# A change to a kernel

A Trainium2 kernel in raw Bass. Each change is traced through the code before it is run; then its result is given, and at the end why.

## The inputs

From the reference program:

~~~python
D_MODEL = 1024
BATCH = 1
SEQ = 256
DEPTH = 2
BLOCK = 128
EPS = 1e-6
NEG = -1e30
MLA_HEADS = 8
MLA_Q_RANK = 256
MLA_KV_RANK = 128
MLA_NOPE = 64
MLA_ROPE = 32
MLA_V = 64
MLA_WIDTH = MLA_HEADS * MLA_V
ROPE_THETA = 10000.0
SWA_HEADS = 8
SWA_KV_HEADS = 2
SWA_GROUP = SWA_HEADS // SWA_KV_HEADS
SWA_HEAD_DIM = 64
SWA_WINDOW = 128
SWA_WIDTH = SWA_HEADS * SWA_HEAD_DIM
SWA_KV_WIDTH = SWA_KV_HEADS * SWA_HEAD_DIM
DIFF_HEADS = 4
DIFF_HEAD_DIM = 64
DIFF_WIDTH = DIFF_HEADS * 2 * DIFF_HEAD_DIM
REL_BUCKETS = 32
REL_MAX_DIST = 128
REL_HEADS = SWA_HEADS + DIFF_HEADS
N_BRANCH = 3
IN_SPLITS = (MLA_Q_RANK, MLA_KV_RANK, MLA_ROPE, MLA_WIDTH,
             SWA_WIDTH, SWA_KV_WIDTH, SWA_KV_WIDTH, SWA_WIDTH,
             DIFF_WIDTH, DIFF_WIDTH, DIFF_WIDTH, DIFF_WIDTH,
             N_BRANCH * D_MODEL)
IN_COLS = sum(IN_SPLITS)
N_EVEN = (DEPTH + 1) // 2
N_ODD = DEPTH // 2
LRU_WIDTH = D_MODEL // 2
LRU_BLOCKS = 8
LRU_BLOCK = LRU_WIDTH // LRU_BLOCKS
TOP_K = 2
def setup_inputs(seed=0):
    out = dict(first_inputs(seed))
    for name, value in second_inputs(seed + 1).items():
        if name != "x":
            out[name + "_2"] = value
    return out
def setup_inputs(seed=0):
    import zlib
    import numpy as np
    out = dict(_drawn_inputs(seed))
    spreads = {}
    factors = {'g_q': 4.65,
     'sink': 8.0,
     'norm_mix_2': 2.936,
     'norm_ffn_2': 2.77,
     'norm_final_2': 8.11,
     'ev_ga_b_2': 8.0,
     'ev_gx_b_2': 8.0,
     'ev_f_b_2': 15.131,
     'od_gate_b_2': 5.156,
     'od_head_norm_2': 4.667}
    for name, (base, spread) in spreads.items():
        noise = np.random.default_rng([zlib.crc32(name.encode()), seed]).standard_normal(out[name].shape)
        drawn = base * np.exp(spread * noise) if base else spread * noise
        out[name] = __import__('jax').numpy.asarray(drawn.astype(out[name].dtype))
    for name, factor in factors.items():
        out[name] = (out[name] * factor).astype(out[name].dtype)
    return out
~~~

## The kernel

This version passes the check below. Parts that the changes do not touch are left out, as marked.

~~~python
from contextlib import ExitStack
import numpy as np
import concourse.bass as bass
from concourse import mybir
F32 = mybir.dt.float32
F32R = mybir.dt.float32r
I32 = mybir.dt.int32
U32 = mybir.dt.uint32
ALU = mybir.AluOpType
ACT = mybir.ActivationFunctionType
AX_X = mybir.AxisListType.X
P = 128
# ... lines 13 to 44 left out
    before = (j < i)
# ... lines 46 to 53 left out
        self.known, self.counts = known, {}
    def tick(self, sem, *step, by=1):
        self.counts[sem.name] = self.counts.get(sem.name, 0) + by
        self.counts[(sem.name, *step)] = self.counts[sem.name]
        return by
    def when(self, sem, *step):
        return self.known.get((sem.name, *step), 1)
def two_blocks(nc, A, C, out, known):
    _, S, D = A["x"].shape
    L = A["w_in"].shape[0]
    KD, NT = D // P, S // P
    FF = A["ev_ffn_w1_2"].shape[2]
    NE, _, FE = A["od_exp_w1_2"].shape[1:]
    SLOT, RING = 2176, 6
    ticks = Ticks(known)
    tick, when = ticks.tick, ticks.when
    ctx = ExitStack()
    dense = ExitStack()
    def sb(name, *shape, dt=F32, within=ctx):
        t = within.enter_context(nc.sbuf_tensor(name, [P, int(np.prod(shape))], dt))[:, :]
        return split(t, *shape)
    def split(t, *shape):
        if len(shape) == 2:
            return t.rearrange("p (a b) -> p a b", b=shape[1])
        if len(shape) == 3:
            return t.rearrange("p (a b c) -> p a b c", b=shape[1], c=shape[2])
        return t
    def sem(name):
        return ctx.enter_context(nc.semaphore(name))
    x = sb("x", KD, S)
    h = sb("h", KD, S)
# ... lines 85 to 90 stand in the diff
        n = int(np.prod(shape))
# ... lines 92 to 110 left out
    tmp = sb("tmp", 2, S, within=dense)
# ... lines 112 to 124 left out
    before, iota = mean[256], mean[128]
# ... lines 126 to 153 left out
    conv = place(4, S + 3)
    xc, yr = place(4, S), place(4, S)
    qf, kf = place(4, S), place(4, S)
    vf = place(NT, 512)
    rg, ig, ag, ug = place(4, S), place(4, S), place(4, S), place(4, S)
    mixed = place(8, S)
    lru_w = place(2, 4, HEAD)
    taken[0] = 0
    gq, gk, glog = place(4, S), place(4, S), place(4, S)
    gv = place(NT, 1024)
# ... lines 164 to 169 left out
    lr = place(S)
    decay = place(4, 4)
    ERING_FIRST = 8
# ... lines 173 to 177 left out
    hidden = place(4, S)
    silu = place(4, S)
    bank = [ctx.enter_context(nc.psum_tensor(f"bank{i}", [P, 512], F32))[:, :] for i in range(8)]
    vec_at, rows = {}, []
# ... lines 182 to 193 left out
    def vec(name, i, n=1):
        a = vec_at[name] + i
        return vecs[:, a:a + n]
# ... lines 197 to 211 left out
    lru_s, lru_p = few(4), few(4)
# ... lines 213 to 223 left out
    slot_loaded = [sem(f"slot_loaded{i}") for i in range(RING)]
    consts_set, rows_ready = sem("consts_set"), sem("rows_ready")
# ... lines 226 to 231 stand in the diff
        sem("ada_ready"), sem("ada1_ready"), sem("ada1_step"), sem("modsum_ready"), sem("table_ready")
    proj_ready = sem("proj_ready")
    tanh_ready = sem("tanh_ready")
    z_ready, cn_ready, rope_ready = sem("z_ready"), sem("cn_ready"), sem("rope_ready")
    scored, exp_ready, prob_ready = sem("scored"), sem("exp_ready"), sem("prob_ready")
    stat_ready, probT_ready, o_ready = sem("stat_ready"), sem("probT_ready"), sem("o_ready")
    oc_ready, y_ready, yo_ready = sem("oc_ready"), sem("y_ready"), sem("yo_ready")
    lru_act, lru_dve = sem("lru_act"), sem("lru_dve")
    clog_ready, hidden_ready, silu_ready = sem("clog_ready"), sem("hidden_ready"), sem("silu_ready")
# ... lines 241 to 249 left out
    stream = []
    where = {}
    loaded_at = []
    def item(key, src, shape=None, copies=None):
        n = len(stream)
        where[key] = n
        shape = shape or tuple(src.shape[1:])
        assert int(np.prod(shape)) <= SLOT
        at = (n % RING) * SLOT
        tile = split(ring[:, at:at + int(np.prod(shape))], *shape)
        copies = copies(tile) if copies else [(tile, src)]
        stream.append((tile, copies))
        loaded_at.append((loaded_at[n - RING] if n >= RING else 0) + 16 * len(copies))
    def cols(name, l, a, b, k=None):
        w = A[name][l]
        return w.rearrange("(k p) n -> p k n", p=P)[:, :, a:b]
# ... lines 266 to 268 left out
    for l in range(L):
# ... lines 270 to 277 left out
        for key, a, b in edges:
# ... lines 279 to 308 left out
        for b, name in (("a", "w_o_mla"), ("b", "w_o_swa"), ("c", "w_o_diff")):
            for i in range(2):
# ... lines 311 to 333 stand in the diff
        return 1
    def psum(eng, *key):
        eng.wait_ge(psum_ready, when(psum_ready, *key))
        return bank[known.get(("bank", *key), 0)]
# ... lines 338 to 344 left out
    SCALE = {"a": float(HEAD + ROPE) ** -0.5, "b": HEAD ** -0.5, "c": HEAD ** -0.5, "f": HEAD ** -0.5}
# ... lines 346 to 380 left out
    def _(pe):
# ... lines 382 to 384 left out
        def claim(group, key, freed_by, *step):
            n = order[group][turn[group] % 4]
            turn[group] += 1
            if n in busy:
                pe.wait_ge(busy[n][0], busy[n][1])
            busy[n] = (freed_by, when(freed_by, *step))
            ticks.counts[("bank", *key)] = n
            return bank[n]
        def take(*key):
            n = where[key]
            pe.wait_ge(slot_loaded[n % RING], loaded_at[n])
            return stream[n][0]
        def release(*key):
            freed_at[where[key]] = (psum_ready, ticks.counts["psum_ready"])
        def chunk(key, group, freed_by, step, K, left, right, cols=S, rows=P, base=0, fresh=None):
            b = claim(group, key, freed_by, *step)
            for k in range(K):
                if fresh:
                    pe.wait_ge(h_ready, when(h_ready, *fresh, k))
                m = nc.tensor.matmul(b[base:base + rows, 0:cols], left(k), right(k), start=(k == 0), stop=(k == K - 1))
            m.then_inc(psum_ready, wrote(*key))
            return b
        def mean_square(key, n, scale, tile=sq, first=0):
# ... lines 408 to 412 left out
        def project(slot, key, n, freed_by, src=h, K=KD, first=0, fresh=None):
            for m in range(n):
                chunk((*key, first + m), "gemm", freed_by, (*key, first + m), K,
                      lambda k: slot[:, k, P * m:P * m + P], lambda k: src[:, k], fresh=fresh if m == 0 else None)
        def project_tokens(slot, key, width, freed_by, src=h, K=KD, a=0):
            b = claim("gemm", key, freed_by, *key)
            for t in range(NT):
                for k in range(K):
# ... lines 421 to 426 stand in the diff
                b = claim("gemm", ("xT", t, g), x_ready, "in", t, g)
# ... lines 428 to 525 left out
        for l in range(L):
# ... lines 527 to 638 left out
            for i in range(4):
                w = take("out", l, i)
                project(w, ("out", l), 2, yo_ready, first=2 * i)
# ... lines 642 to 659 stand in the diff
                if g == 0:
                    pe.wait_ge(lru_dve, when(lru_dve, "conv", c))
                b = claim("gemm", ("lru", g, c), lru_act, "gate", g, c)
                for half in range(2):
                    r = slice(HEAD * half, HEAD * half + HEAD)
# ... lines 665 to 677 stand in the diff
                if 4 + n in busy:
# ... lines 679 to 745 stand in the diff
            for t in range(NT):
                m = nc.tensor.transpose(b[:, P * t:P * t + P], kstate[:, hd, P * t:P * t + P], ident)
            m.then_inc(psum_ready, wrote("kst", hd))
            pe.wait_ge(gla_act, when(gla_act, "kst", hd))
            o2 = [claim("attn", ("go", hd, e), gla_act, "o", hd, e) for e in range(2)]
            for t in range(NT):
                tok = slice(P * t, P * t + P)
# ... lines 753 to 759 stand in the diff
                                     gscore[:, t], start=True, stop=False, skip_group_check=True)
# ... lines 761 to 793 left out
        for name, src, ready in (("h", h, None), ("x", x, None)):
# ... lines 795 to 810 left out
        UP = [(0, 1), (2, 3)]
# ... lines 812 to 835 left out
        m.then_inc(item_products, tick(item_products, by=max(span(item_products), 1)))
# ... lines 837 to 846 stand in the diff
            def up(blk, w, b):
                for half in range(2):
                    q = nth[w, blk, half]
                    hi, lo = weights(q, 4)
# ... lines 851 to 859 left out
            def down(blk):
                pe.wait_ge(item_vector, at(item_vector, i, "hT", blk))
                for half in range(2):
                    q = nth[2, blk, half]
                    hi, lo = weights(q, 2)
                    for k in range(2):
                        c = 2 * half + k
                        for n in range(2):
                            col = slice(512 * n, 512 * n + 512)
                            m = product(bank[Y[n]], (hT_hi[:, c], hT_lo[:, c]), (hi[:, k, col], lo[:, k, col]),
                                        blk == 0 and c == 0, blk == NBLK - 1 and c == 3)
                    m.then_inc(item_products, tick(item_products, "half", q))
# ... lines 872 to 904 left out
    def _(act):
        def fetch(s, dst, src, **how):
            act.dma_start(dst, src, **how).then_inc(s, tick(s, by=16))
        for dst, ap, n, end in rows:
# ... lines 909 to 922 left out
        for dst, name in ((rot, "rot"), (cos, "cos"), (sin, "sin")):
# ... lines 924 to 931 left out
        nc.scalar.activation(lame, b[:, 0:2 * L], ACT.Exp).then_inc(lame_ready, tick(lame_ready, "lame"))
        act.wait_ge(lines_out, when(lines_out, "all"))
# ... lines 934 to 943 stand in the diff
                .then_inc(root_ready, tick(root_ready, *key))
        def copy_out(key, dst, n=S):
            b = psum(act, *key)
            nc.scalar.activation(dst, b[0:dst.shape[0], 0:n], ACT.Copy).then_inc(proj_ready, tick(proj_ready, *key))
# ... lines 948 to 995 left out
        for l in range(L):
# ... lines 997 to 1048 left out
            for c in range(KD):
# ... lines 1050 to 1052 left out
                nc.scalar.activation(yo[:, c], b[:, 0:S], ACT.Copy, scale=0.5)\
# ... lines 1054 to 1060 stand in the diff
        for g, name in enumerate(("ev_ga_w_2", "ev_gx_w_2")):
            for half in range(2):
# ... lines 1063 to 1083 stand in the diff
                b = psum(act, "lru", g, c)
                nc.scalar.activation((rg, ig)[g][:, c], b[:, 0:S], ACT.Tanh, scale=0.5,
                                     bias=halfb[:, 4 * g + c:4 * g + c + 1]).then_inc(lru_act, tick(lru_act, "gate", g, c))
        act.wait_ge(lru_dve, when(lru_dve, "loga"))
        nc.scalar.activation(ag, rg, ACT.Exp).then_inc(lru_act, tick(lru_act, "a"))
        nc.scalar.activation(ug, rg, ACT.Tanh).then_inc(lru_act, tick(lru_act, "tanh"))
        act.wait_ge(lru_dve, when(lru_dve, "gelu_arg"))
        nc.scalar.activation(conv[:, :, 0:S], conv[:, :, 0:S], ACT.Tanh, scale=float(np.sqrt(2.0 / np.pi)))\
# ... lines 1092 to 1121 stand in the diff
            nc.scalar.activation(glog[:, c], b[:, 0:S], ACT.Identity, bias=vec("od_gate_b_2", c))\
                .then_inc(gla_act, tick(gla_act, "glog", c))
        act.wait_ge(gla_dve, when(gla_dve, "abs"))
        nc.scalar.activation(kintra, kintra, ACT.Exp, scale=-1.0).then_inc(gla_act, tick(gla_act, "exp"))
        act.wait_ge(gla_dve, when(gla_dve, "one"))
        nc.scalar.activation(kintra, kintra, ACT.Ln).then_inc(gla_act, tick(gla_act, "ln"))
        for hd in range(4):
# ... lines 1129 to 1132 left out
            nc.scalar.activation(decay[:, hd], glog[:, hd, 63:256:64], ACT.Exp).then_inc(gla_act, tick(gla_act, "decay", hd))
            for n in range(CHUNKS):
# ... lines 1135 to 1148 stand in the diff
                    .then_inc(sq_ready, tick(sq_ready, "gla", hd, e))
                nc.scalar.activation(go[:, 2 * hd + e], b[:, 0:S], ACT.Copy).then_inc(gla_act, tick(gla_act, "o", hd, e))
# ... lines 1151 to 1157 left out
        for name, dst in (("h", h_tok), ("x", acc)):
# ... lines 1159 to 1172 left out
        m.then_inc(item_scalar, tick(item_scalar, by=max(span(item_scalar), 1)))
# ... lines 1174 to 1215 left out
        nc.scalar.activation(ssum, ssum, ACT.Sqrt, scale=1.0 / D, bias=eps).then_inc(last_scalar, tick(last_scalar, "root"))
    @block.vector
    def _(dve):
        V = nc.vector
        def link(m):
            m.then_inc(dve_step, tick(dve_step))
            dve.wait_ge(dve_step, ticks.counts["dve_step"])
        def bank_of(*key):
            return bank[known.get(("bank", *key), 0)]
# ... lines 1225 to 1349 left out
        for l in range(L):
# ... lines 1351 to 1409 left out
                m = V.scalar_tensor_tensor(yo[:, c], yo[:, c], gpost[:, c:c + 1], r, ALU.mult, ALU.mult)
# ... lines 1411 to 1426 stand in the diff
            .then_inc(clog_ready, tick(clog_ready, "flog"))
        dve.wait_ge(clog_ready, when(clog_ready, "flog"))
        V.scalar_tensor_tensor(tmp[0:8, 0], clog[0:8, 2], -1.0, clog[0:8, 2], ALU.mult, ALU.max).then_inc(clog_ready, tick(clog_ready, "abs"))
        V.scalar_tensor_tensor(lru_p, vec("ev_lambda_2", 0, 4), -1.0, vec("ev_lambda_2", 0, 4), ALU.mult, ALU.max)\
            .then_inc(lru_dve, tick(lru_dve, "lam_abs"))
# ... lines 1432 to 1438 stand in the diff
                m = V.scalar_tensor_tensor(xc[:, c], conv[:, c, j:j + S], vec("ev_conv_w_2", 4 * j + c), xc[:, c],
                                           ALU.mult, ALU.add)
# ... lines 1441 to 1448 stand in the diff
        link(V.tensor_tensor(lru_s, lru_s, lru_p, ALU.mult))
# ... lines 1450 to 1461 left out
        link(V.tensor_tensor_scan(clog[0:8, 2], rstd[0:8, 1], tmp[0:8, 1], 0.0, ALU.mult, ALU.add))
# ... lines 1463 to 1468 stand in the diff
        m.then_inc(lru_dve, tick(lru_dve, "loga"))
        dve.wait_ge(lru_act, when(lru_act, "gate", 1, 3))
# ... lines 1471 to 1483 left out
        dve.wait_ge(lru_act, when(lru_act, "gelu"))
        link(V.scalar_tensor_tensor(yr, conv[:, :, 0:S], 1.0, yr, ALU.add, ALU.mult))
# ... lines 1486 to 1511 stand in the diff
        V.tensor_scalar(kintra, kintra, 1.0, None, ALU.add).then_inc(gla_dve, tick(gla_dve, "one"))
# ... lines 1513 to 1516 left out
        for hd in range(4):
# ... lines 1518 to 1520 left out
        for hd in range(4):
            dve.wait_ge(gla_act, when(gla_act, "es", hd))
            V.scalar_tensor_tensor(qdec[:, hd], gq[:, hd], float(P) ** -0.5, qdec[:, hd], ALU.mult, ALU.mult)
# ... lines 1524 to 1529 stand in the diff
                    b = psum(dve, "gs", hd, n // 2)
                    V.tensor_tensor(gscore[:, n // 2], b[:, 0:P], chunkmask, ALU.mult)\
# ... lines 1532 to 1537 stand in the diff
                if n == 0:
                    m = V.tensor_copy(gstate[:, hd], b[:, 0:S])
                else:
                    dve.wait_ge(gstate_ready, when(gstate_ready, hd, n - 1))
                    m = V.scalar_tensor_tensor(gstate[:, hd], gstate[:, hd], decay[:, hd, n:n + 1], b[:, 0:S],
# ... lines 1543 to 1548 stand in the diff
                c = 2 * hd + e
# ... lines 1550 to 1620 left out
        m.then_inc(item_vector, tick(item_vector, by=max(span(item_vector), 1)))
# ... lines 1622 to 1698 left out
    def _(sp):
# ... lines 1700 to 1703 left out
        def load(e, q):
            w, blk, half = halves[q]
            dst = ring_slot(q)
            if w == 2:
                src, dst = w2[e, 2 * blk + half], split(dst, 2, D)
            else:
                src, dst = w13[w][e, half][:, :, BLK * blk:BLK * blk + BLK], split(dst, 4, BLK)
            sp.dma_start(dst, src).then_inc(expert_loaded[q % ERING], 16)
        sp.wait_ge(loaded_rows, when(loaded_rows, "all"))
        for n, (_, copies) in enumerate(stream):
            if n >= RING:
# ... lines 1715 to 1725 stand in the diff
            load(0, q)
# ... lines 1727 to 1754 left out
def kernel(**inputs):
# ... lines 1756 to 1759 left out
    known = {}
    for _ in range(3):
        nc = bacc.Bacc("TRN2", target_bir_lowering=False, num_devices=1)
        A = {n: nc.dram_tensor(f"in_{n}", a.shape, mybir.dt.from_np(a.dtype), kind="ExternalInput").ap()
             for n, a in arrays.items()}
        C = {n: nc.dram_tensor(f"const_{n}", a.shape, F32, kind="ExternalInput").ap() for n, a in constants.items()}
        out = nc.dram_tensor("out", arrays["x"].shape, F32, kind="ExternalOutput").ap()
        known = two_blocks(nc, A, C, out, known)
# ... lines 1768 to 1770 left out
~~~

## The check

Each version is built for the chip and then run in the instruction-level simulator with its race detector on. The run must end, and the outputs must be finite and agree with the reference within bounds. A version can fail by a data race, a semaphore race, a deadlock, NaN or inf, wrong values, a read of memory that it has not written, or a refusal by the build. The simulator fills memory that was never written with NaN and refuses most reads of bytes that still belong to an earlier tile. The race detector takes semaphore waits and drains, with what follows from them, as order. Queue order serves between TensorE's matmuls and transposes, except in the row-tile case below; on another engine it does not order a compute instruction's write after an earlier compute instruction's read, whatever the distance. It also counts as data races, when nothing orders them, two engines on one PSUM bank and 32-partition quadrant, reads included; two matmuls from different row tiles of one tiling mode into one bank and quadrant; and two Pool instructions in which different Q7 cores both read or both write the same 16 partitions, the cores being counted from each operand's start partition. A wait on an engine's compute instruction covers its earlier compute instructions. Most reads of SBUF or PSUM bytes last written under another tensor's name are refused, padding included.

## Change 1, to the kernel above

~~~diff
--- before.py
+++ after.py
@@ -85,6 +85,13 @@
     BLK = 512
     EHALF, ERING = KD * BLK // 2, 14
     POOL = EHALF * ERING
+    PIECE, PIECES = KD * P, 4
+    with ExitStack() as over:
+        sb("below_hidden", 4096, within=over)
+        hidden_hi, hidden_lo = (sb("hidden_" + n, 4, S, dt=F32R, within=over) for n in ("hi", "lo"))
+        sb("below_pieces", 10240, within=over)
+        piece_hi, piece_lo = (sb("piece_" + n, PIECES, PIECE, dt=F32R, within=over) for n in ("hi", "lo"))
+        left_hi, left_lo = (sb("left_" + n, KD, S, dt=F32R, within=over) for n in ("hi", "lo"))
     pool = ctx.enter_context(nc.sbuf_tensor("pool", [P, POOL], F32))[:, :]
     taken = [0]
     def place(*shape):
@@ -226,6 +233,8 @@
     psum_ready = sem("psum_ready")
     act_step, dve_step = sem("act_step"), sem("dve_step")
     x_ready, h_ready, sq_ready, rstd_ready = sem("x_ready"), sem("h_ready"), sem("sq_ready"), sem("rstd_ready")
+    left_hi_ready, left_ready = sem("left_hi_ready"), sem("left_ready")
+    piece_hi_ready, piece_ready = sem("piece_hi_ready"), sem("piece_ready")
     lame_ready, root_ready = sem("lame_ready"), sem("root_ready")
     vecs_ready, mod_ready, const_ready = sem("vecs_ready"), sem("mod_ready"), sem("const_ready")
     ada_ready, ada1_ready, ada1_step, modsum_ready, table_ready = \
@@ -311,23 +320,42 @@
                 item(("wo" + b, l, i), cols(name, l, 512 * i, 512 * i + 512))
         for i in range(4):
             item(("out", l, i), cols("w_out", l, 256 * i, 256 * i + 256))
-    for key, a, b in (("xr", 0, 256), ("xr1", 256, 512), ("yr", 512, 768), ("yr1", 768, 1024), ("qf", 1024, 1280),
-                      ("qf1", 1280, 1536), ("kf", 1536, 1792), ("kf1", 1792, 2048), ("vf", 2048, 2304),
-                      ("vf1", 2304, 2568)):
-        item((key,), cols("ev_w_in_2", 0, a, b))
+    item(("flog",), cols("ev_w_in_2", 0, 2560, 2568))
+    EVEN_IN = [name + "1" * j for name in ("xr", "yr", "qf", "kf", "vf") for j in range(2)]
+    for n, key in enumerate(EVEN_IN):
+        item((key,), cols("ev_w_in_2", 0, 256 * n, 256 * n + 256))
     for i in range(4):
         item(("evout", i), cols("ev_w_out_2", 0, 256 * i, 256 * i + 256))
-    for i in range(FF // 256):
-        item(("f1", i), cols("ev_ffn_w1_2", 0, 256 * i, 256 * i + 256))
-        item(("f3", i), cols("ev_ffn_w3_2", 0, 256 * i, 256 * i + 256))
-        item(("f2", i), A["ev_ffn_w2_2"][0][256 * i:256 * i + 256].rearrange("(k p) n -> p k n", p=P))
-    for key, a, b in (("gq", 0, 256), ("gq1", 256, 512), ("gk", 512, 768), ("gk1", 768, 1024), ("lr", 3072, 3088), ("gv", 1024, 1280),
-                      ("gv1", 1280, 1536), ("gv2", 1536, 1792), ("gv3", 1792, 2048), ("gg", 2048, 2304),
-                      ("gg1", 2304, 2560), ("gg2", 2560, 2816), ("gg3", 2816, 3072)):
-        item((key,), cols("od_w_in_2", 0, a, b))
+    NF = FF // 256
+    for i in range(NF + 1):
+        if i < NF:
+            item(("f1", i), cols("ev_ffn_w1_2", 0, 256 * i, 256 * i + 256))
+            item(("f3", i), cols("ev_ffn_w3_2", 0, 256 * i, 256 * i + 256))
+        if i > 0:
+            item(("f2", i - 1), A["ev_ffn_w2_2"][0][256 * i - 256:256 * i].rearrange("(k p) n -> p k n", p=P))
+    ODD_IN = ["gq", "gq1", "gk", "gk1", "gv", "gv1", "gv2", "gv3", "gg", "gg1", "gg2", "gg3"]
+    for n, key in enumerate(ODD_IN):
+        if key == "gv":
+            item(("lr",), cols("od_w_in_2", 0, 3072, 3088))
+        item((key,), cols("od_w_in_2", 0, 256 * n, 256 * n + 256))
     for i in range(4):
         item(("odout", i), cols("od_w_out_2", 0, 256 * i, 256 * i + 256))
     item(("router",), cols("od_router_2", 0, 0, NE))
+    pieces = [((key,), j) for key in EVEN_IN for j in range(2)] + [(("evout", i), j) for i in range(4) for j in range(2)]
+    for i in range(NF + 1):
+        if i < NF:
+            pieces += [((w, i), j) for j in range(2) for w in ("f1", "f3")]
+        if i > 0:
+            pieces += [(("f2", i - 1), j) for j in range(2)]
+    pieces += [((key,), j) for key in ODD_IN for j in range(2)]
+    piece_no = {pc: n for n, pc in enumerate(pieces)}
+    piece_used = {}
+    def piece_source(n):
+        key, j = pieces[n]
+        tile = stream[where[key]][0]
+        return tile[:, j] if key[0] == "f2" else tile[:, :, P * j:P * j + P]
+    def piece_tiles(n, *shape):
+        return [split(t[:, n % PIECES], *shape) for t in (piece_hi, piece_lo)]
     written, freed_at = {}, {}
     def wrote(*key):
         tick(psum_ready, *key)
@@ -421,6 +449,39 @@
                     m = nc.tensor.matmul(b[:, t * width:(t + 1) * width], src[:, k, t * P:t * P + P],
                                          slot[:, k, a:a + width], start=(k == 0), stop=(k == K - 1))
             m.then_inc(psum_ready, wrote(*key))
+        def product(b, left, right, first, last):
+            nc.tensor.matmul(b, left[0], right[0], start=first, stop=False, skip_group_check=True)
+            nc.tensor.matmul(b, left[0], right[1], start=False, stop=False, skip_group_check=True)
+            return nc.tensor.matmul(b, left[1], right[0], start=False, stop=last, skip_group_check=True)
+        def take_piece(key, j, *shape):
+            n = piece_no[key, j]
+            pe.wait_ge(piece_ready, when(piece_ready, n))
+            return piece_tiles(n, *shape)
+        def release_piece(key, j):
+            piece_used[piece_no[key, j]] = ticks.counts["psum_ready"]
+        def project_piece(item_key, j, key, freed_by, fresh=None):
+            w = take_piece(item_key, j, KD, P)
+            b = claim("gemm", key, freed_by, *key)
+            for k in range(KD):
+                if fresh:
+                    pe.wait_ge(left_ready, when(left_ready, *fresh, k))
+                m = product(b[:, 0:S], [t[:, k] for t in w], (left_hi[:, k], left_lo[:, k]), k == 0, k == KD - 1)
+            m.then_inc(psum_ready, wrote(*key))
+            release_piece(item_key, j)
+        def project_tokens_pieces(item_key, key, freed_by):
+            for j in range(2):
+                take_piece(item_key, j)
+            n = piece_no[item_key, 0] % PIECES
+            w = [t[:, n:n + 2].rearrange("p j (k n) -> p j k n", k=KD) for t in (piece_hi, piece_lo)]
+            b = claim("gemm", key, freed_by, *key)
+            for t in range(NT):
+                for k in range(KD):
+                    m = product(b[:, t * 256:t * 256 + 256],
+                                [a[:, k, t * P:t * P + P] for a in (left_hi, left_lo)], [a[:, :, k] for a in w],
+                                k == 0, k == KD - 1)
+            m.then_inc(psum_ready, wrote(*key))
+            for j in range(2):
+                release_piece(item_key, j)
         pe.wait_ge(x_in, when(x_in, "ident"))
         for t in range(NT):
             for g in range(2):
@@ -642,18 +703,16 @@
                 release("out", l, i)
             mean_square(("post", l), KD, 1024)
         mean_square(("mix", 0), KD, 1024)
-        for name in ("xr", "yr", "qf", "kf", "vf"):
-            for j in range(2):
-                w = take(name + "1" * j)
-                if name == "vf":
-                    project_tokens(w, ("vf", j), 256, proj_ready)
-                else:
-                    project(w, (name,), 2, proj_ready, first=2 * j,
-                            fresh=("mix", 0) if (name, j) == ("xr", 0) else None)
-                if name == "vf" and j == 1:
-                    chunk(("flog",), "gemm", clog_ready, ("flog",), KD, lambda k: w[:, k, 256:264],
-                          lambda k: h[:, k], rows=8)
-                release(name + "1" * j)
+        w = take("flog")
+        chunk(("flog",), "gemm", clog_ready, ("flog",), KD, lambda k: w[:, k], lambda k: h[:, k], rows=8,
+              fresh=("mix", 0))
+        release("flog")
+        for n, name in enumerate(("xr", "yr", "qf", "kf")):
+            for c in range(4):
+                project_piece((name + "1" * (c // 2),), c % 2, (name, c), proj_ready,
+                              fresh=("mix", 0) if n == c == 0 else None)
+        for j in range(2):
+            project_tokens_pieces(("vf" + "1" * j,), ("vf", j), proj_ready)
         pe.wait_ge(loaded_block2, when(loaded_block2, "all"))
         for g in range(2):
             for c in range(4):
@@ -665,13 +724,8 @@
                     m = nc.tensor.matmul(b[r, 0:S], lru_w[r, g, c], xc[r, c], start=True, stop=True)
                 m.then_inc(psum_ready, wrote("lru", g, c))
         run_units(FOX, lambda n: None)
-        for c in range(4):
-            pe.wait_ge(lru_dve, when(lru_dve, "mixed", c))
-            pe.wait_ge(o_ready, when(o_ready, "f", 0, 2 * c + 1))
-        for i in range(4):
-            w = take("evout", i)
-            project(w, ("evout",), 2, x_ready, first=2 * i, src=mixed)
-            release("evout", i)
+        for c in range(KD):
+            project_piece(("evout", c // 2), c % 2, ("evout", c), x_ready, fresh=("mixed",) if c == 0 else None)
         mean_square(("ffn", 0), KD, 1024)
         def clear_sums():
             for n in range(4):
@@ -679,67 +733,54 @@
                     pe.wait_ge(*busy.pop(4 + n))
                 nc.tensor.matmul(bank[4 + n], zeros_sb[:, 0:P], zeros_sb, start=True, stop=False,
                                  skip_group_check=True)
-        def down(w, hd, j, last=False):
-            for m_ in range(KD):
-                m = nc.tensor.matmul(bank[4 + m_ // 2][:, S * (m_ % 2):S * (m_ % 2) + S], w[:, j, P * m_:P * m_ + P],
-                                     hd, start=False, stop=last, skip_group_check=True)
+        def down(i, j, last):
+            w = take_piece(("f2", i), j)
+            n = (2 * i + j) % 4
+            for c in range(KD):
+                m = product(bank[4 + c // 2][:, S * (c % 2):S * (c % 2) + S], [t[:, P * c:P * c + P] for t in w],
+                            (hidden_hi[:, n], hidden_lo[:, n]), False, last)
             return m
         pe.wait_ge(consts_set, when(consts_set, "zeros"))
         clear_sums()
-        NF = FF // 256
         def up(i):
-            w1, w3 = take("f1", i), take("f3", i)
             for j in range(2):
                 b = claim("gemm", ("up", i, j), hidden_ready, "ffn", i, j)
-                for a, w in enumerate((w1, w3)):
+                for a, name in enumerate(("f1", "f3")):
+                    w = take_piece((name, i), j, KD, P)
                     for k in range(KD):
                         if i == j == a == 0:
-                            pe.wait_ge(h_ready, when(h_ready, "ffn", 0, k))
-                        m = nc.tensor.matmul(b[:, S * a:S * a + S], w[:, k, P * j:P * j + P], h[:, k],
-                                             start=(k == 0), stop=(k == KD - 1))
-                m.then_inc(psum_ready, wrote("up", i, j))
-            release("f1", i)
-            release("f3", i)
+                            pe.wait_ge(left_ready, when(left_ready, "ffn", 0, k))
+                        m = product(b[:, S * a:S * a + S], [t[:, k] for t in w], (left_hi[:, k], left_lo[:, k]),
+                                    k == 0, k == KD - 1)
+                    m.then_inc(psum_ready, wrote("up", i, j, a))
+                    release_piece((name, i), j)
         up(0)
         for i in range(NF):
             if i + 1 < NF:
                 up(i + 1)
-            w = take("f2", i)
             for j in range(2):
-                pe.wait_ge(hidden_ready, when(hidden_ready, "ffn", i, j))
-                m = down(w, hidden[:, (2 * i + j) % 4], j, last=(i == NF - 1 and j == 1))
-            m.then_inc(psum_ready, wrote("down", i))
-            release("f2", i)
+                pe.wait_ge(hidden_ready, when(hidden_ready, "parts", i, j))
+                m = down(i, j, i == NF - 1 and j == 1)
+                m.then_inc(psum_ready, wrote("down", i, j))
+                release_piece(("f2", i), j)
         for n in range(4):
             busy[4 + n] = (x_ready, when(x_ready, "ffn", 2 * n + 1))
         mean_square(("mix", 1), KD, 1024)
         for name in ("gq", "gk"):
-            for j in range(2):
-                w = take(name + "1" * j)
-                project(w, (name,), 2, proj_ready, first=2 * j, fresh=("mix", 1) if (name, j) == ("gq", 0) else None)
-                release(name + "1" * j)
+            for c in range(4):
+                project_piece((name + "1" * (c // 2),), c % 2, (name, c), proj_ready,
+                              fresh=("mix", 1) if (name, c) == ("gq", 0) else None)
         w = take("lr")
         chunk(("lr",), "gemm", proj_ready, ("lr",), KD, lambda k: w[:, k], lambda k: h[:, k], rows=16)
         release("lr")
-        w = take("gv")
-        project_tokens(w, ("gv", 0), 256, proj_ready)
-        release("gv")
+        project_tokens_pieces(("gv",), ("gv", 0), proj_ready)
         pe.wait_ge(proj_ready, when(proj_ready, "lr"))
         pe.wait_ge(loaded_gla, when(loaded_gla, "all"))
         for c in range(4):
             chunk(("glog", c), "gemm", gla_act, ("glog", c), 1, lambda k: w2lr[0:16, P * c:P * c + P],
                   lambda k: lr[0:16, :])
         for j in range(1, 4):
-            w = take("gv" + str(j))
-            project_tokens(w, ("gv", j), 256, proj_ready)
-            release("gv" + str(j))
-        def output_gate(hd, e):
-            key = "gg" + ["", "1", "2", "3"][hd]
-            w = take(key)
-            chunk(("gg", 2 * hd + e), "gemm", z_ready, ("gg", 2 * hd + e), KD,
-                  lambda k: w[:, k, P * e:P * e + P], lambda k: h[:, k])
-            if e:
-                release(key)
+            project_tokens_pieces(("gv" + str(j),), ("gv", j), proj_ready)
         for hd in range(4):
             pe.wait_ge(gla_dve, when(gla_dve, "kstate", hd))
             b = claim("gemm", ("kst", hd), gla_act, "kst", hd)
@@ -753,7 +794,7 @@
                 b = claim("gemm", ("gs", hd, t), gscore_ready, hd, t)
                 nc.tensor.matmul(b[:, 0:P], kintra[:, hd, tok], qdec[:, hd, tok], start=True, stop=True)\
                     .then_inc(psum_ready, wrote("gs", hd, t))
-                output_gate(hd, t)
+                project_piece(("gg" + ["", "1", "2", "3"][hd],), t, ("gg", 2 * hd + t), z_ready)
                 pe.wait_ge(gscore_ready, when(gscore_ready, hd, t))
                 for e in range(2):
                     nc.tensor.matmul(o2[e][:, tok], gv[:, t, S * hd + P * e:S * hd + P * e + P],
@@ -837,10 +878,6 @@
         ticks.counts[("item_products", "begin")] = ticks.counts["item_products"]
         count = pe.value_load(item_count[0:1, 0:1].bitcast(I32), min_val=NE, max_val=MAXI)
         with pe.Fori(0, count) as i:
-            def product(b, lhs, w, first, last):
-                nc.tensor.matmul(b, lhs[0], w[0], start=first, stop=False)
-                nc.tensor.matmul(b, lhs[1], w[0], start=False, stop=False)
-                return nc.tensor.matmul(b, lhs[0], w[1], start=False, stop=last)
             def weights(q, a):
                 pe.wait_ge(item_vector, at(item_vector, i, "lo", q))
                 return [split(w[q % 3], a, EHALF // a) for w in (w_hi, w_lo)]
@@ -934,10 +971,24 @@
         shifted = bass.AP(tensor=scratch.tensor, offset=0, ap=[[1, P], [512, 12], [1, 384]])
         act.dma_start(table_up, shifted).then_inc(table_in, tick(table_in, "all", by=16))
         act.wait_ge(loaded_tables, when(loaded_tables, "all"))
-        def squares(key, n, src, ready):
+        def squares(key, n, src, ready, behind=lambda k: None):
             for k in range(n):
                 act.wait_ge(*ready(k))
                 nc.scalar.activation(sq[:, k], src[:, k], ACT.Square).then_inc(sq_ready, tick(sq_ready, *key, k))
+                behind(k)
+        def piece_upper(n):
+            if n >= len(pieces):
+                return
+            i = where[pieces[n][0]]
+            act.wait_ge(slot_loaded[i % RING], loaded_at[i])
+            if n >= PIECES:
+                act.wait_ge(psum_ready, piece_used[n - PIECES])
+            src = piece_source(n)
+            nc.scalar.activation(piece_tiles(n, *src.shape[1:])[0], src, ACT.Copy)\
+                .then_inc(piece_hi_ready, tick(piece_hi_ready, n))
+        def left_upper(key, k, src, *ready):
+            act.wait_ge(*ready)
+            nc.scalar.activation(left_hi[:, k], src, ACT.Copy).then_inc(left_hi_ready, tick(left_hi_ready, *key, k))
         def root(*key, slot=0):
             b = psum(act, "ms", *key)
             nc.scalar.activation(rstd[:, slot], b[:, 0:S], ACT.Sqrt, bias=eps)\
@@ -1054,7 +1105,13 @@
                     .then_inc(yo_ready, tick(yo_ready, "out", l, c))
             root("post", l)
         squares(("mix", 0), KD, x, lambda k: (x_ready, when(x_ready, "l", L - 1, k)))
+        for n in range(2):
+            piece_upper(n)
         root("mix", 0)
+        for k in range(KD):
+            left_upper(("mix", 0), k, h[:, k], h_ready, when(h_ready, "mix", 0, k))
+        for n in range(2, PIECES):
+            piece_upper(n)
         act.wait_ge(psum_ready, when(psum_ready, "ms", "mix", 0))
         fetch(loaded_block2, causal.rearrange("p a b -> p (a b)"), C["causal"])
         fetch(loaded_block2, pick[0:8].rearrange("p a b -> p (a b)"), C["pick"])
@@ -1063,21 +1120,25 @@
                 fetch(loaded_block2, lru_w[HEAD * half:HEAD * half + HEAD, g],
                       A[name][0].rearrange("(c a) i j -> a i c j", a=2)[half])
         ticks.counts[("loaded_block2", "all")] = ticks.counts["loaded_block2"]
-        for c in range(4):
-            copy_out(("xr", c), conv[:, c, 3:3 + S])
-        for name, dst in (("yr", yr), ("qf", qf), ("kf", kf)):
+        for i, (name, dst) in enumerate((("xr", conv[:, :, 3:3 + S]), ("yr", yr), ("qf", qf), ("kf", kf))):
             for c in range(4):
                 copy_out((name, c), dst[:, c])
+                piece_upper(4 * i + c + PIECES)
+            if name == "xr":
+                act.wait_ge(clog_ready, when(clog_ready, "abs"))
+                nc.scalar.activation(tmp[0:8, 0], tmp[0:8, 0], ACT.Exp, scale=-1.0)\
+                    .then_inc(lru_act, tick(lru_act, "fexp"))
+                act.wait_ge(lru_dve, when(lru_dve, "lam_abs"))
+                nc.scalar.activation(lru_p, lru_p, ACT.Exp, scale=-1.0).then_inc(lru_act, tick(lru_act, "lam"))
+            if name == "yr":
+                act.wait_ge(clog_ready, when(clog_ready, "one"))
+                nc.scalar.activation(tmp[0:8, 0], tmp[0:8, 0], ACT.Ln).then_inc(lru_act, tick(lru_act, "fln"))
         for j in range(2):
             b = psum(act, "vf", j)
             nc.scalar.activation(vf[:, :, 256 * j:256 * j + 256], b.rearrange("p (t n) -> p t n", t=NT), ACT.Copy)\
                 .then_inc(proj_ready, tick(proj_ready, "vf", j))
-        act.wait_ge(clog_ready, when(clog_ready, "abs"))
-        nc.scalar.activation(tmp[0:8, 0], tmp[0:8, 0], ACT.Exp, scale=-1.0).then_inc(lru_act, tick(lru_act, "fexp"))
-        act.wait_ge(clog_ready, when(clog_ready, "one"))
-        nc.scalar.activation(tmp[0:8, 0], tmp[0:8, 0], ACT.Ln).then_inc(lru_act, tick(lru_act, "fln"))
-        act.wait_ge(lru_dve, when(lru_dve, "lam_abs"))
-        nc.scalar.activation(lru_p, lru_p, ACT.Exp, scale=-1.0).then_inc(lru_act, tick(lru_act, "lam"))
+            for n in range(2):
+                piece_upper(16 + 2 * j + n + PIECES)
         act.wait_ge(lru_dve, when(lru_dve, "halfb"))
         for g in range(2):
             for c in range(4):
@@ -1092,30 +1153,48 @@
             .then_inc(lru_act, tick(lru_act, "gelu"))
         act.wait_ge(lru_dve, when(lru_dve, "under_root"))
         nc.scalar.activation(ug, ug, ACT.Sqrt, scale=-1.0).then_inc(lru_act, tick(lru_act, "root"))
+        for c in range(4):
+            left_upper(("mixed",), c, mixed[:, c], lru_dve, when(lru_dve, "mixed", c))
         run_units(FOX, lambda n: None)
-        squares(("ffn", 0), KD, x, lambda k: (x_ready, when(x_ready, "evout", k)))
+        for c in range(4):
+            left_upper(("mixed",), 4 + c, mixed[:, 4 + c], o_ready, when(o_ready, "f", 0, 2 * c + 1))
+        EVOUT, UP = piece_no[("evout", 0), 0], piece_no[("f1", 0), 0]
+        squares(("ffn", 0), KD, x, lambda k: (x_ready, when(x_ready, "evout", k)),
+                behind=lambda k: piece_upper(EVOUT + k + PIECES))
         root("ffn", 0)
-        NF = FF // 256
-        for n in range(2 * NF):
-            b = psum(act, "up", n // 2, n % 2)
-            if n >= 4:
-                act.wait_ge(hidden_ready, when(hidden_ready, "ffn", (n - 4) // 2, n % 2))
-            nc.scalar.activation(silu[:, n % 4], b[:, 0:S], ACT.Silu).then_inc(silu_ready, tick(silu_ready, "ffn", n))
+        for k in range(KD):
+            left_upper(("ffn", 0), k, h[:, k], h_ready, when(h_ready, "ffn", 0, k))
+        for p in range(UP, piece_no[("gq",), 0]):
+            (name, *i), j = pieces[p]
+            if name == "f3":
+                n = 2 * i[0] + j
+                b = bank[known.get(("bank", "up", i[0], j), 0)]
+                act.wait_ge(psum_ready, when(psum_ready, "up", i[0], j, 1))
+                if n >= 4:
+                    act.wait_ge(hidden_ready, when(hidden_ready, "ffn", (n - 4) // 2, n % 2))
+                nc.scalar.activation(silu[:, n % 4], b[:, 0:S], ACT.Silu).then_inc(silu_ready, tick(silu_ready, "ffn", n))
+            piece_upper(p + PIECES)
         squares(("mix", 1), KD, x, lambda k: (x_ready, when(x_ready, "ffn", k)))
         root("mix", 1)
+        for k in range(KD):
+            left_upper(("mix", 1), k, h[:, k], h_ready, when(h_ready, "mix", 1, k))
         act.wait_ge(psum_ready, when(psum_ready, "ms", "mix", 1))
         fetch(loaded_gla, chunkmask, C["chunkmask"])
         fetch(loaded_gla, restart, C["restart"])
         fetch(loaded_gla, w2lr[0:16, :], A["od_gate_w2_2"][0])
         ticks.counts[("loaded_gla", "all")] = ticks.counts["loaded_gla"]
-        for name, dst in (("gq", gq), ("gk", gk)):
+        GQ, GV, GG = (piece_no[(key,), 0] for key in ("gq", "gv", "gg"))
+        for i, (name, dst) in enumerate((("gq", gq), ("gk", gk))):
             for c in range(4):
                 copy_out((name, c), dst[:, c])
+                piece_upper(GQ + 4 * i + c + PIECES)
         copy_out(("lr",), lr[0:16, :])
         def values_out(j):
             b = psum(act, "gv", j)
             nc.scalar.activation(gv[:, :, 256 * j:256 * j + 256], b.rearrange("p (t n) -> p t n", t=NT), ACT.Copy)\
                 .then_inc(proj_ready, tick(proj_ready, "gv", j))
+            for n in range(2):
+                piece_upper(GV + 2 * j + n + PIECES)
         values_out(0)
         for c in range(4):
             b = psum(act, "glog", c)
@@ -1135,14 +1214,15 @@
                 nc.scalar.activation(kstate[:, hd, 64 * n:64 * n + 64], glog[:, hd, 64 * n:64 * n + 64], ACT.Exp,
                                      scale=-1.0, bias=glog[:, hd, 64 * n + 63:64 * n + 64])\
                     .then_inc(gla_act, tick(gla_act, "es", hd))
-        for j in range(1, 4):
-            values_out(j)
+            if hd < 3:
+                values_out(hd + 1)
         for hd in range(4):
             b = psum(act, "kst", hd)
             nc.scalar.activation(kstate_t[:, hd].rearrange("p a b -> p (a b)"), b[:, 0:S], ACT.Copy)\
                 .then_inc(gla_act, tick(gla_act, "kst", hd))
             for e in range(2):
                 half_tanh(("gg", 2 * hd + e), gz[:, 2 * hd + e])
+                piece_upper(GG + 2 * hd + e + PIECES)
             for e in range(2):
                 b = psum(act, "go", hd, e)
                 nc.scalar.activation(sq[:, 2 * hd + e], b[:, 0:S], ACT.Square)\
@@ -1411,16 +1491,36 @@
             link(m)
             for c in range(KD):
                 V.tensor_tensor(x[:, c], x[:, c], yo[:, c], ALU.add).then_inc(x_ready, tick(x_ready, "l", l, c))
-        def normed(key, weights):
+        def piece_lower(n):
+            if n >= len(pieces):
+                return
+            dve.wait_ge(piece_hi_ready, when(piece_hi_ready, n))
+            src = piece_source(n)
+            hi, lo = piece_tiles(n, *src.shape[1:])
+            V.tensor_tensor(lo, src, hi.bitcast(F32), ALU.subtract).then_inc(piece_ready, tick(piece_ready, n))
+            freed_at[where[pieces[n][0]]] = (piece_ready, ticks.counts["piece_ready"])
+        def left_lower(key, k, src):
+            dve.wait_ge(left_hi_ready, when(left_hi_ready, *key, k))
+            V.tensor_tensor(left_lo[:, k], src, left_hi[:, k].bitcast(F32), ALU.subtract)\
+                .then_inc(left_ready, tick(left_ready, *key, k))
+        def normed(key, weights, parts=False):
             r = inverse_root(*key)
-            for k in range(KD):
-                V.scalar_tensor_tensor(h[:, k], x[:, k], weights(k), r, ALU.mult, ALU.mult)\
-                    .then_inc(h_ready, tick(h_ready, *key, k))
-        def residual(*key):
+            for k in range(KD + 2):
+                if k < KD:
+                    V.scalar_tensor_tensor(h[:, k], x[:, k], weights(k), r, ALU.mult, ALU.mult)\
+                        .then_inc(h_ready, tick(h_ready, *key, k))
+                if parts and k > 1:
+                    left_lower(key, k - 2, h[:, k - 2])
+        def residual(*key, behind=lambda c: None):
             for c in range(KD):
                 b = psum(dve, *key, c)
                 V.tensor_tensor(x[:, c], b[:, 0:S], x[:, c], ALU.add).then_inc(x_ready, tick(x_ready, *key, c))
-        normed(("mix", 0), lambda k: vec("norm_mix_2", k))
+                behind(c)
+        for n in range(2):
+            piece_lower(n)
+        normed(("mix", 0), lambda k: vec("norm_mix_2", k), parts=True)
+        for n in range(2, PIECES):
+            piece_lower(n)
         link(V.memset(conv[:, :, 0:3], 0.0))
         b = psum(dve, "flog")
         V.tensor_scalar(clog[0:8, 2], b[0:8, 0:S], fb[0:8, 0:1], None, ALU.add)\
@@ -1432,7 +1532,7 @@
         V.tensor_scalar(halfb[:, 0:4], vec("ev_ga_b_2", 0, 4), 0.5, None, ALU.mult)
         V.tensor_scalar(halfb[:, 4:8], vec("ev_gx_b_2", 0, 4), 0.5, None, ALU.mult)\
             .then_inc(lru_dve, tick(lru_dve, "halfb"))
-        for c in range(4):
+        def convolve(c):
             dve.wait_ge(proj_ready, when(proj_ready, "xr", c))
             link(V.tensor_scalar(xc[:, c], conv[:, c, 0:S], vec("ev_conv_w_2", c), vec("ev_conv_b_2", c), ALU.mult, ALU.add))
             for j in range(1, 4):
@@ -1441,8 +1541,14 @@
                 if j < 3:
                     link(m)
             m.then_inc(lru_dve, tick(lru_dve, "conv", c))
+        for n in range(PIECES, 8):
+            piece_lower(n)
         dve.wait_ge(lru_act, when(lru_act, "fexp"))
         V.tensor_scalar(tmp[0:8, 0], tmp[0:8, 0], 1.0, None, ALU.add).then_inc(clog_ready, tick(clog_ready, "one"))
+        for n in range(8, 16):
+            piece_lower(n)
+            if n % 2:
+                convolve((n - 8) // 2)
         dve.wait_ge(lru_act, when(lru_act, "lam"))
         link(V.tensor_scalar(lru_s, lru_p, 2.0, None, ALU.add))
         link(V.reciprocal(lru_s, lru_s))
@@ -1463,6 +1569,8 @@
         V.tensor_scalar(clog[0:8, 0], clog[0:8, 2], 1.0 / SCALE["f"], None, ALU.mult)
         V.tensor_scalar(clog[0:8, 1], clog[0:8, 2], -1.0 / SCALE["f"], None, ALU.mult)\
             .then_inc(clog_ready, tick(clog_ready, "all"))
+        for n in range(16, 20 + PIECES):
+            piece_lower(n)
         for c in range(4):
             dve.wait_ge(lru_act, when(lru_act, "gate", 0, c))
             m = V.tensor_scalar(rg[:, c], rg[:, c], 1.0, nsp[:, c:c + 1], ALU.add, ALU.mult)
@@ -1486,26 +1594,41 @@
         for c in range(4):
             V.scalar_tensor_tensor(mixed[:, c], rg[:, c], 0.5, yr[:, c], ALU.mult, ALU.mult)\
                 .then_inc(lru_dve, tick(lru_dve, "mixed", c))
+        for c in range(4):
+            left_lower(("mixed",), c, mixed[:, c])
         dve.wait_ge(loaded_block2, when(loaded_block2, "all"))
         run_units(FOX)
+        for c in range(4, KD):
+            left_lower(("mixed",), c, mixed[:, c])
         V.memset(zeros_sb, 0.0).then_inc(consts_set, tick(consts_set, "zeros"))
-        residual("evout")
-        normed(("ffn", 0), lambda k: vec("norm_ffn_2", k))
-        NF = FF // 256
-        for n in range(2 * NF):
-            i, j = divmod(n, 2)
-            if n >= 4:
-                dve.wait_ge(psum_ready, when(psum_ready, "down", i - 2))
-            dve.wait_ge(silu_ready, when(silu_ready, "ffn", n))
-            V.tensor_tensor(hidden[:, n % 4], silu[:, n % 4], bank_of("up", i, j)[:, S:2 * S], ALU.mult)\
-                .then_inc(hidden_ready, tick(hidden_ready, "ffn", i, j))
+        EVOUT, UP = piece_no[("evout", 0), 0], piece_no[("f1", 0), 0]
+        residual("evout", behind=lambda c: piece_lower(EVOUT + c + PIECES))
+        normed(("ffn", 0), lambda k: vec("norm_ffn_2", k), parts=True)
+        for p in range(UP, piece_no[("gq",), 0]):
+            (name, *i), j = pieces[p]
+            if name == "f3":
+                i, n = i[0], 2 * i[0] + j
+                dve.wait_ge(psum_ready, when(psum_ready, "up", i, j, 1))
+                dve.wait_ge(silu_ready, when(silu_ready, "ffn", n))
+                V.tensor_tensor(hidden[:, n % 4], silu[:, n % 4], bank_of("up", i, j)[:, S:2 * S],
+                                ALU.mult).then_inc(hidden_ready, tick(hidden_ready, "ffn", i, j))
+                dve.wait_ge(hidden_ready, when(hidden_ready, "ffn", i, j))
+                if n >= 4:
+                    dve.wait_ge(psum_ready, when(psum_ready, "down", i - 2, j))
+                link(V.tensor_copy(hidden_hi[:, n % 4], hidden[:, n % 4]))
+                V.tensor_tensor(hidden_lo[:, n % 4], hidden[:, n % 4], hidden_hi[:, n % 4].bitcast(F32), ALU.subtract)\
+                    .then_inc(hidden_ready, tick(hidden_ready, "parts", i, j))
+            piece_lower(p + PIECES)
         def add_sums(name, *key):
             dve.wait_ge(psum_ready, when(psum_ready, *key))
             for c in range(KD):
                 V.tensor_tensor(x[:, c], bank[4 + c // 2][:, S * (c % 2):S * (c % 2) + S], x[:, c], ALU.add)\
                     .then_inc(x_ready, tick(x_ready, name, c))
-        add_sums("ffn", "down", NF - 1)
-        normed(("mix", 1), lambda k: vec("norm_mix_2", 8 + k))
+        add_sums("ffn", "down", NF - 1, 1)
+        normed(("mix", 1), lambda k: vec("norm_mix_2", 8 + k), parts=True)
+        GQ, GV, GG = (piece_no[(key,), 0] for key in ("gq", "gv", "gg"))
+        for n in range(10):
+            piece_lower(GQ + n + PIECES)
         dve.wait_ge(gla_act, when(gla_act, "glog", 3))
         V.scalar_tensor_tensor(kintra, glog, -1.0, glog, ALU.mult, ALU.max).then_inc(gla_dve, tick(gla_dve, "abs"))
         dve.wait_ge(gla_act, when(gla_act, "exp"))
@@ -1524,6 +1647,8 @@
             V.tensor_tensor(kintra[:, hd], gk[:, hd], kintra[:, hd], ALU.mult)
             V.tensor_tensor(kstate[:, hd], gk[:, hd], kstate[:, hd], ALU.mult)\
                 .then_inc(gla_dve, tick(gla_dve, "kstate", hd))
+            for n in range(2 * (hd < 3)):
+                piece_lower(GV + 2 * hd + 2 + n + PIECES)
         for hd in range(4):
             for n in range(CHUNKS):
                 if n % 2 == 0:
@@ -1532,6 +1657,7 @@
                         .then_inc(gscore_ready, tick(gscore_ready, hd, n // 2))
                     if n:
                         gate("gg", gz[:, 2 * hd], 2 * hd)
+                        piece_lower(GG + 2 * hd + PIECES)
                 if n == CHUNKS - 1:
                     continue
                 b = psum(dve, "gst", hd, n)
@@ -1543,6 +1669,7 @@
                                                ALU.mult, ALU.add)
                 m.then_inc(gstate_ready, tick(gstate_ready, hd, n))
             gate("gg", gz[:, 2 * hd + 1], 2 * hd + 1)
+            piece_lower(GG + 2 * hd + 1 + PIECES)
             r = inverse_root("gla", hd, slot=hd)
             dve.wait_ge(gla_act, when(gla_act, "o", hd, 1))
             for e in range(2):
@@ -1715,11 +1842,8 @@
                 sp.wait_ge(*freed_at[n - RING])
             for tile, src in copies:
                 sp.dma_start(tile, src).then_inc(slot_loaded[n % RING], 16)
-            if n == where[("gv3",)]:
-                for q in range(ERING - ERING_FIRST):
-                    load(0, q)
         sp.wait_ge(psum_ready, when(psum_ready, "ms", "gla", 3))
-        for q in range(ERING - ERING_FIRST, ERING - 2):
+        for q in range(ERING - 2):
             load(0, q)
         sp.wait_ge(psum_ready, when(psum_ready, "odout", KD - 1))
         for q in range(ERING - 2, ERING):
~~~

### Trace

1. Hunks in order.
- Allocation: scratch tensors in a temporary stack (`hidden_hi/lo`, `piece_hi/lo`, `left_hi/lo`, F32R), closed before `pool`.
- Four new semaphores.
- Stream: `flog` becomes its own item, `lr` comes before `gv`, `f2` is delayed by one trip; new `pieces` list.
- TensorE: `product`, `project_piece`, `project_tokens_pieces`; the even, FFN and odd projections use pieces; `product` leaves the `Fori` body.
- ScalarE: `piece_upper`, `left_upper`; Exp/Ln work moves earlier.
- VectorE: `piece_lower`, `left_lower`, hidden parts, `convolve` split out.
- SP: early expert loads removed.

2. Space. `POOL` = 2048·14 = 28672 words. The overlay is 4096+2048+10240+8192+4096 = 28672, so `pool` lands on the same bytes if allocation restarts there: hidden parts at 4096–6144, pieces at 16384–24576, left at 24576–28672. If `place` starts at 0 for `conv`, the printed part of the even phase takes 1036+2048+2048+1024+4096+2048+512 = 12812 words, below 16384. The offset is left out, as are lines 164–169 and 173–177.

3. Are bytes read under the wrong name? `kf`/`vf` may lie on `hidden_hi`, but FOX reads them before the evout residual, and VectorE writes `hidden_hi` only after that. `gv` may cover it later; ScalarE writes it after `x_ready "ffn"`, which follows `("down", NF - 1, 1)`. Pieces, left and hidden parts are each fully written under their own name before being read.

4. First-block readers under `piece_hi`: `piece_upper(0)` follows `squares(("mix", 0)…)`, which waits for every `x_ready` of the last layer. That chain ends the block's readers, so the first write is ordered.

5. Piece slots. `piece_upper(n)` waits `slot_loaded` and, for n ≥ 4, `piece_used[n - 4]`, a TensorE count taken after the matmuls. `piece_lower(n)` waits `piece_hi_ready`, so `piece_lo` inherits that order. The ring slot is freed at `piece_ready`, after both readers. TensorE waits `piece_ready`.

6. Coverage of lowers: 0–3; 4–7; 8–15; 16–23; 24–31 behind evout; FFN p+4 up to GQ+3; GQ+4..13; GQ+14..19 in the `hd < 3` trips; GG+4..7, that is GQ+20..23. Uppers: 0–3, 4–19 in four copy loops, 20–23 with `vf`, 24–31 in `squares`, FFN to GQ+3, GQ+4..11, then `values_out(0..3)` give GQ+12..19, and the gate trips GQ+20..23. The two lists agree.

7. Can the even phase lock? ScalarE finishes uppers 4–7 before waiting `clog_ready "abs"`; VectorE reaches "abs" after lower 3, then lowers 4–7, then waits `fexp`, issued straight after "abs". ScalarE's `yr` copies need lowers 4–7, already passed. "one" precedes lowers 8–15. `kf` gives uppers 16–19, and lowers 16–23 come before the `gate` waits. No cycle in the printed lines.

8. `lam` now precedes `fln` on `lru_act`, where it used to follow. Could VectorE have used `lam` as cover for the Ln? Lines 1450–1461 hold the use of `tmp[0:8, 0]` and are left out. Nothing printed shows a missing wait.

9. Left buffers. `left_upper(("mixed",) …)` overwrites `left_hi` after ScalarE has waited `("vf", 1)`, TensorE's last read. VectorE's earlier reads precede `lru_dve "mixed"`. The ffn set follows `x_ready ("evout", 7)`; the odd set follows `x_ready ("ffn", 7)`. `left_lower` waits `left_hi_ready`, itself after `h_ready`, which orders VectorE's read of its own `h`.

10. Removed evout waits: `lru_dve "mixed"` and `o_ready "f"` left TensorE. ScalarE now waits both, and TensorE waits `left_ready` for all eight k when c is 0.

11. FFN, i = 0: TensorE uses f1 j0, f3 j0, f1 j1, f3 j1 as pieces 28–31, the list's order. Then `up(1)`, then `f2(0)`, again the list's order. ScalarE waits `("up", i, j, 1)`, so neither half-bank is read while the other is written. At n = 4, `hidden` slot 0 is rewritten after the read that made `hidden_lo` at n = 0; the wait on `("ffn", 0, 1)` at n = 1 counts past `("parts", 0, 0)`, so that write is ordered. `hidden_hi` waits `("down", i - 2, j)`, and `down(0)` is issued before `up(2)`. The `link` orders the copy before the subtract.

12. Last FFN trips: p = GQ−1 makes `piece_upper(GQ+3)` wait the final `f2` use, which needs hidden parts and piece GQ−1, already made. `add_sums` waits the same key that `wrote` records.

13. PSUM bits. In `up`, the f3 group's `start` clears the bank's bits only after the f1 group is complete, and data stays. The Trainium skill's PSUM page says the clear touches bits only, so f1's sums survive. `down` accumulates on banks whose bits and zeros `clear_sums` set.

14. Token products: gv's first piece is GQ+8 with GQ = 28+6·NF, even, and 16 and 18 for `vf`, so `t[:, n:n + 2]` stays within four slots. The moving operand is [128, 2, 128] against a [128, 256] output: 256 elements each. The skill gives element steps in later dims as legal; whether the builder insists on equal rank is not shown.

15. Odd phase: `gv2` needs GQ+12,13, lowered before VectorE waits `glog 3`. `gv3` needs GQ+14,15, lowered in hd 0 after `es 0`; ScalarE issues `values_out(1)` after that es, with no dependence on `gv3`. gg piece GG+4 is needed at hd 2 and lowered at hd 0.

16. Stream: `loaded_at` counts 16 per load per slot; item m+6 loads only after item m is lowered or released. Router waits for `gg2`, lowered at hd 1. No cycle with SP.

17. Expert loads: q 0–5 previously went early, apparently to the upper slots now holding pieces and left. All twelve wait `("ms", "gla", 3)`, issued on TensorE after every gg product, so those bytes are dead. The Fori `product` keeps the same three terms with hi/lo order swapped, harmless to the sum.

18. Operands: F32R is written by ScalarE and VectorE outputs and read back through `bitcast(F32)`. Both are SBUF operands starting at partition 0. Dropping lo·lo costs little precision.

19. Weighing: no certain fault is found. The riskiest new access is the overlaid `piece_lo` write against TensorE's reads, closed by `act.wait_ge(psum_ready, piece_used[n - PIECES])`. Residual doubts are the unseen `fln` wait, the unseen placements and the 3-D moving operand. The forecast is a pass.

Verdict before the run: it passes the check (chance of passing: 75 in 100).

### Result

The version passed the check.

## Why change 1 passed

A near version failed with a data race:

~~~text
PsumBankConflict: PSUM bank conflict (core 0): Activation READ(bank0) and the earlier DVE READ(bank0) both use PSUM bank 0, partitions 0-31, and nothing orders them: the earlier instruction is DVE instruction #915 and engine Activation is only synchronized with DVE instructions through #913.
Prior Instruction I-10788 : DVE TensorTensor wait:S[silu_ready]>=1 out=[dt.float32@pool_set:[[28672, 128], [1, 256]]] in=[dt.float32@pool_set+1024:[[28672, 128], [1, 256]], dt.float32@bank0_set+256:[[512, 128], [1, 256]]] op=AluOpType.mult  update:S[hidden_ready]++1
[cut]
~~~

From that version to this one:

~~~diff
--- before.py
+++ after.py
@@ -1169,6 +1169,6 @@
             if name == "f3":
                 n = 2 * i[0] + j
-                b = bank[known.get(("bank", "up", i[0], j, 0), 0)]
-                act.wait_ge(psum_ready, when(psum_ready, "up", i[0], j, 0))
+                b = bank[known.get(("bank", "up", i[0], j), 0)]
+                act.wait_ge(psum_ready, when(psum_ready, "up", i[0], j, 1))
                 if n >= 4:
                     act.wait_ge(hidden_ready, when(hidden_ready, "ffn", (n - 4) // 2, n % 2))
@@ -1611,5 +1611,5 @@
                 dve.wait_ge(psum_ready, when(psum_ready, "up", i, j, 1))
                 dve.wait_ge(silu_ready, when(silu_ready, "ffn", n))
-                V.tensor_tensor(hidden[:, n % 4], silu[:, n % 4], bank[known.get(("bank", "up", i, j, 0), 0)][:, S:2 * S],
+                V.tensor_tensor(hidden[:, n % 4], silu[:, n % 4], bank_of("up", i, j)[:, S:2 * S],
                                 ALU.mult).then_inc(hidden_ready, tick(hidden_ready, "ffn", i, j))
                 dve.wait_ge(hidden_ready, when(hidden_ready, "ffn", i, j))
~~~

The place most easily broken is the FFN's pairing of two products in one bank. `claim("gemm", ("up", i, j), hidden_ready, "ffn", i, j)` records the bank under a three-part name, while `wrote("up", i, j, a)` records the count under a four-part name. The readers must use the first for the bank and the second for the wait.

This version does: both engines look up `("up", i, j)`, and ScalarE waits for `("up", i[0], j, 1)`, when both halves are written. VectorE reads after `silu_ready`. TensorE refills the bank only after `hidden_ready`, so a later ScalarE read of that bank is ordered too.

The near version looked up `("bank", "up", …, 0)`, a name that `claim` never records, so `known.get(…, 0)` gave bank 0 for every n. The message fits: VectorE's read at `bank0_set+256`, with `silu_ready>=1`, is n = 0's multiply. The ScalarE read is likely n = 1's Silu. It knew VectorE only through #913, not #915.

The rule is the checker's: two engines on one bank and quadrant need an order, reads included. The PSUM page reports the same hazard on trn2. The near version's wait on part 0 alone also allowed ScalarE to read while `f3` was being written; that fault by itself was not run.

The trace in hindsight. The forecast was right. Step 11 decided the FFN, closing the half-bank risk with the wait for `("up", i, j, 1)`. It did not check the bank lookup against the name `claim` records, which is the near version's reported fault, and step 19 ranked `piece_lo` as riskier.

Step 16 is false in "Router waits for `gg2`, lowered at hd 1": gg2 is GG+4 and GG+5, and `piece_lower(GG + 2 * hd + 1 + PIECES)` lowers GG+5 at hd 0. The absence of a cycle stands.

Steps 2, 4 and 8 rested on left-out lines, step 14 on unseen builder behaviour. The pass settles these doubts for the check: the unseen placements, the `fln` wait and the 3-D moving operand.

To carry over. When a change splits one completion key into several while the bank is still claimed once, check that each reader's bank lookup uses the exact key recorded at the claim, since a default of 0 hides a miss. Check too that the wait names the last product written to that bank.
